# A change to a kernel

A Trainium2 kernel in raw Bass. Each change is traced through the code before it is run; then its result is given, and at the end why.

## The inputs

From the reference program:

~~~python
D_MODEL = 1024
BATCH = 1
SEQ = 512
DEPTH = 2
DEC_BATCH = 8
DEC_SEQ = 8
PAST_LEN = 2048
PAGE_SIZE = 128
HEAD_DIM = 64
A_HEADS = 8
A_KV_HEADS = 2
IDX_HEADS = 8
IDX_DIM = 64
TOPK_MAX = 256
B_HEADS = 8
C_HEADS = 8
C_KV_HEADS = 4
D_FF = 4 * D_MODEL
ROPE_THETA = 10000.0
NORM_EPS = 1e-6
SUBLN_EPS = 1e-5
Q_BLOCK = 128
A_Q_W = A_HEADS * HEAD_DIM
A_KV_W = A_KV_HEADS * HEAD_DIM
IDX_Q_W = IDX_HEADS * IDX_DIM
B_W = B_HEADS * HEAD_DIM
AB_SECTIONS = (A_Q_W, A_KV_W, A_KV_W, IDX_Q_W, IDX_DIM, IDX_HEADS, B_W, B_W, B_W)
AB_IN_W = A_Q_W + 2 * A_KV_W + IDX_Q_W + IDX_DIM + IDX_HEADS + 3 * B_W
AB_OUT_W = A_Q_W + B_W
C_Q_W = C_HEADS * 2 * HEAD_DIM
C_KV_W = C_KV_HEADS * 2 * HEAD_DIM
C_IN_W = C_Q_W + 2 * C_KV_W
kernel_name = 'hybrid_dsa_stickbreak_diffattn_step'
~~~

The reference program's inputs, by name, type and shape:

~~~text
x_prompt: float32 [1, 512, 1024]
x_sample: float32 [8, 8, 1024]
cache_a_k: float32 [1, 160, 128, 2, 64]
cache_a_v: float32 [1, 160, 128, 2, 64]
cache_a_kidx: float32 [1, 160, 128, 64]
cache_b_k: float32 [1, 160, 128, 8, 64]
cache_b_v: float32 [1, 160, 128, 8, 64]
cache_c_k: float32 [1, 160, 128, 4, 128]
cache_c_v: float32 [1, 160, 128, 4, 128]
page_table: int32 [8, 16]
norm_mix_pre: float32 [2, 1024]
norm_mix_post: float32 [2, 1024]
norm_ffn_pre: float32 [2, 1024]
norm_ffn_post: float32 [2, 1024]
w_in_ab: float32 [1, 1024, 2888]
w_out_ab: float32 [1, 1024, 1024]
w_in_c: float32 [1, 1024, 2048]
w_out_c: float32 [1, 1024, 1024]
c_lambda_q1: float32 [1, 64]
c_lambda_k1: float32 [1, 64]
c_lambda_q2: float32 [1, 64]
c_lambda_k2: float32 [1, 64]
c_subln: float32 [1, 128]
w_up: float32 [2, 1024, 4096]
w_down: float32 [2, 4096, 1024]
~~~

## The kernel

This version passes the check below. Parts that the changes do not touch are left out, as marked.

~~~python
import math
from contextlib import ExitStack
import concourse.bass as bass
import numpy as np
from concourse import mybir
F32 = mybir.dt.float32
I32 = mybir.dt.int32
ALU = mybir.AluOpType
ACT = mybir.ActivationFunctionType
AX = mybir.AxisListType
ds = bass.ds
P = 128
D = 1024
KD = D // P
SEQ = 512
NB, NQ = 8, 8
NS = NB * NQ
T = SEQ + NS
TH = T // 2
PAGES = 16
GP = 4
HD = 64
SCALE = HD ** -0.5
BIG = 1.0e30
EPS, SUB_EPS = 1e-6, 1e-5
LAMBDA_INIT = 0.8 - 0.6 * math.exp(-0.3 * 1)
KEYS = PAGES * P
KN = KEYS + NS
KPAD = KEYS + P
TOP_PROMPT, TOP_SAMPLE = 128, 256
HALF = KEYS // 2
IW = HALF + NS
OFF = [0, 128, 384, 768]
PW = 1280
N_AB, N_C, N_UP, N_OUT = 18, 12, 32, 8
RING = 4
G_AB = 0
G_OUT0 = G_AB + N_AB
G_UP0 = G_OUT0 + N_OUT
G_DN0 = G_UP0 + N_UP
G_C = G_DN0 + N_UP
G_OUT1 = G_C + N_C
G_UP1 = G_OUT1 + N_OUT
G_DN1 = G_UP1 + N_UP
G_ALL = G_DN1 + N_UP
O_AB = 0
O_OUT0 = O_AB + N_AB
O_UP0 = O_OUT0 + N_OUT
O_DN0 = O_UP0 + N_UP
O_C = O_DN0 + KD
O_OUT1 = O_C + N_C
O_UP1 = O_OUT1 + N_OUT
O_DN1 = O_UP1 + N_UP
CONST = [("ones", 128), ("ident", 128), ("rot", 128), ("zeros", 128), ("cos", T), ("sin", T),
         ("tri", 128), ("strict", 128), ("mask_i", NS), ("mask_b", NB // 2 * NS), ("mask_c", NB * NS),
         ("expand", 128), ("qmask", NS), ("sel_a", 64), ("sel_b", 64), ("sel_c", 64),
         ("kvmask", 2), ("bmask", 4),
         ("coef", 2), ("topk", 4), ("topk_neg", 4)]
COFF = {}
CW = 0
# ... lines 61 to 63 left out
def constants():
    c = np.zeros((P, CW), np.float32)
    def put(name, value):
        c[:value.shape[0], COFF[name]:COFF[name] + value.shape[1]] = value
# ... lines 68 to 77 left out
    pos = np.concatenate([np.arange(SEQ), np.tile(np.arange(KEYS, KEYS + NQ), NB)]).astype(np.float32)
# ... lines 79 to 104 left out
def trunk(nc, x_t, weights, w_v_ab, w_v_c, gains, subln, lambdas, const, pages, kidx, kv_ab, kv_c,
          y_t, ak_t, ik_t, bk_t, v_ab, ck_t, v_c):
    with ExitStack() as ctx:
        def sb(name, width, dt=F32):
            return ctx.enter_context(nc.sbuf_tensor(name, [P, width], dt))
        def sem(name):
            return ctx.enter_context(nc.semaphore(name))
        n_phys = kidx.shape[0]
        cst = sb("cst", CW)
        C = {n: cst[:, COFF[n]:COFF[n] + w] for n, w in CONST}
# ... lines 115 to 117 left out
        hs = sb("hs", KD * T)[:].rearrange("p (c t) -> p c t", c=KD)
        wr0 = sb("wring", RING * D)
        wring = wr0[:].rearrange("p (r k m) -> p r k m", r=RING, k=KD)
        ptab = ctx.enter_context(nc.sbuf_tensor("ptab", [1, NB * PAGES], I32))
        isel = sb("isel", 16, I32)
        arena = sb("arena", 33768)
# ... lines 124 to 127 left out
        def area(start, width):
            return arena[:, start:start + width]
        U = area(0, 32 * T).rearrange("p (c t) -> p c t", c=32)
        FB0 = 32 * T
        fb = area(FB0, KD * T).rearrange("p (c t) -> p c t", c=KD)
        RNG0 = 23528
        KVR = 4
        GW = GP * 640
        kv_ring = area(RNG0, KVR * GW).rearrange("p (s x) -> p s x", s=KVR)
        norm0 = sb("norm", 4 * T)
        sqs = norm0[:, 0:2 * T].rearrange("p (s t) -> p s t", s=2)
        rstd = norm0[:, 2 * T:3 * T]
        acc = norm0[:, 3 * T:4 * T]
        rope_t = sqs[:, 0]
        IK, IQ, AQ, AK, BQ, BK = 0, 1, 5, 9, 10, 14
        N_I = IQ + 4
        USES0 = 2 * NB
        VW = 648
# ... lines 146 to 152 left out
        wv = area(RNG0 + 2 * GW, KD * 640).rearrange("p (k w) -> p k w", k=KD)
        qc = area(0, 12 * T).rearrange("p (c t) -> p c t", c=12)
        vc0 = 12 * T
        vtc = area(vc0, 5 * 512).rearrange("p (t w) -> p t w", t=5)
        trc = vc0 + 5 * 512
        wvc = area(trc, KD * 512).rearrange("p (k w) -> p k w", k=KD)
        ps = [ctx.enter_context(nc.psum_tensor(f"ps{i}", [P, 1024], F32)) for i in range(4)]
        loads, loads0 = sem("loads"), sem("loads0")
        x_landed = [sem(f"x_landed{i}") for i in range(KD // 2)]
        acc_ready, stat_done, sqx_ready = sem("acc_ready"), sem("stat_done"), sem("sqx_ready")
        sq0_ready, sq0_used = sem("sq0_ready"), sem("sq0_used")
        wv_landed = sem("wv_landed")
        w_landed = [sem(f"w_landed{i}") for i in range(RING)]
        w_used = sem("w_used")
        dense_out = sem("dense_out")
        rot_done, rope_done = sem("rot_done"), sem("rope_done")
        rope_read = sem("rope_read")
        sq_ready, sq_used = sem("sq_ready"), sem("sq_used")
        rstd_ready = sem("rstd_ready")
        half_done, acc_half, stat_half, rstd_half = sem("half_done"), sem("acc_half"), sem("stat_half"), sem("rstd_half")
        relu_sq = sem("relu_sq")
        vtok_ready, vtok_out = sem("vtok_ready"), sem("vtok_out")
        ready0 = sem("ready0")
        ptab_landed = sem("ptab_landed")
        kidx_landed = [sem(f"kidx_landed{p}") for p in range(NB // 2)]
        kidx_landed_pool = [sem(f"kidx_landed_pool{p}") for p in range(2)]
        kv_landed = [sem(f"kv_landed{i}") for i in range(KVR)]
        kv_free = [sem(f"kv_free{i}") for i in range(KVR)]
        stored = sem("stored")
        h_ready, x_ready = sem("h_ready"), sem("x_ready")
# ... lines 183 to 189 left out
        PH = {"I": {n: sem(f"pI_{n}") for n in ("qk", "read", "soft")}}
# ... lines 191 to 193 left out
        SM = {}
# ... lines 195 to 202 left out
        UNITS_A, UNITS_AB, STEPS_AB = 16, 32, 38
        ROT_A = 8
# ... lines 205 to 211 left out
        UNITS_C, STEPS_C = 32, 36
# ... lines 213 to 218 left out
        def heads_turned(t):
            return [(0, 1)] if unit_ab(t)[4] <= 1 else [(0,), (1,)]
        def rounds_to(t):
            return sum(len(heads_turned(x)) for x in range(t))
        def uses_k0(p):
            return 4 * p - 2 if p else 0
        def uses_v0(p):
            return 4 * p + 4 if p < NB // 2 - 1 else USES0 - 2
# ... lines 227 to 229 left out
        def uses_k(b):
            return USES0 + (2 * b - 1 if b else 0)
        def uses_v(b):
            return USES0 + (2 * b + 2 if b < NB - 1 else 2 * NB - 1)
        UNITS_OF = {"C": [(r, i) for r in range(2) for i in range(4)]}
# ... lines 235 to 265 left out
        UNITS_I = [(2 * it + r, i) for it in range(2) for r in range(2) for i in range(1, 4)]
        AT_NEW = 11
        ORDER_I = "P0 P1 P2 S0 P3 P4 P5 S1 P6 P7 P8 S2 P9 P10 N S3 P11".split()
        SEL_W = [IW] + [(i + 1) * P for i in range(1, 4)]
        SEL_AT = [sum(SEL_W[:j]) for j in range(5)]
# ... lines 271 to 273 left out
        eq_p, cum_p, out_p = (area(512 * j, 512) for j in range(3))
        assert KPAD + 704 <= N_I * T
        cnt, sgn, kk, thr_b, keep_f, above, rest = (selw[:, 4 * j:4 * j + 4] for j in range(7))
        init_s = selw[:, 40:41]
        other = selw[:, 41:42]
        cand_i, thr_i, bit_i, keep_i = (isel[:, 4 * j:4 * j + 4] for j in range(4))
        SPLIT = [2, 1, 2, 1]
        SQ_BASE = [sum(KD + SPLIT[x] for x in range(c)) for c in range(4)]
        HALF_BASE = [sum(SPLIT[:c]) for c in range(4)]
        OPENED = [2 * c for c in range(4)]
        def thalf(ap, h):
            return ap[..., h * TH:(h + 1) * TH]
        block = ctx.enter_context(nc.Block())
        def load_index_keys(eng, p, s, h, landed_sem):
            for g in range(PAGES // 2):
                t = p * 2 * PAGES + s * PAGES + h * 8 + g
                page = eng.value_load(ptab[0:1, t:t + 1], min_val=0, max_val=n_phys - 1)
                eng.dma_start(kx[s][64 * h:64 * h + 64, p * 1024 + g * P:p * 1024 + (g + 1) * P],
                              kidx[ds(page, 1)].rearrange("o d t -> (o d) t")).then_inc(landed_sem, 16)
        def load_slot(eng, slot, source, width, v, at, n):
            pages_of = []
# ... lines 295 to 300 left out
            for pp, page in enumerate(pages_of):
                eng.dma_start(kv_ring[:, slot, pp * width:(pp + 1) * width],
                              source[v, ds(page, 1)].rearrange("o p x -> (o p) x")).then_inc(kv_landed[slot], 16)
        def load_pair(eng, mine, v, p, n):
            for g in range(4):
# ... lines 306 to 308 left out
        def load_layer0(eng, mine):
            load_pair(eng, mine, 0, 0, 0)
            with eng.Fori(1, NB // 2) as p:
                load_pair(eng, mine, 0, p, p * 4 - 2)
                load_pair(eng, mine, 1, p - 1, p * 4)
            load_pair(eng, mine, 1, NB // 2 - 1, USES0 - 2)
        def load_batch(eng, mine, v, b, n):
            for g in mine:
                load_slot(eng, g, kv_c, 512, v, b * PAGES + g * GP, n)
        def load_layer1(eng, mine):
            with eng.Fori(1, NB) as b:
                load_batch(eng, mine, 0, b, b * 2 + (USES0 - 1))
                load_batch(eng, mine, 1, b - 1, b * 2 + USES0)
            load_batch(eng, mine, 1, NB - 1, USES0 + 2 * NB - 1)
        @block.sync
        def _(sp):
            n0 = COFF["rot"]
            sp.dma_start(cst[:, 0:n0], const[:, 0:n0]).then_inc(loads0, 16)
            sp.dma_start(gain[:], gains).then_inc(loads0, 16)
            sp.dma_start(ptab[:], pages).then_inc(ptab_landed, 16)
            for k in range(0, KD, 2):
                sp.dma_start(xs[:, k:k + 2], x_t[:, k:k + 2]).then_inc(x_landed[k // 2], 16)
            sp.wait_ge(x_landed[2], 16)
            sp.dma_start(cst[:, n0:CW], const[:, n0:CW]).then_inc(loads, 16)
            sp.dma_start(small[:, 8:9], subln).then_inc(loads, 16)
            sp.dma_start(pen_p[:, 0:256], lambdas.rearrange("(o n) -> o n", o=1).broadcast_to([P, 256])).then_inc(loads, 16)
            sp.wait_ge(ptab_landed, 16)
            for p in range(NB // 2):
                for h in range(2):
                    load_index_keys(sp, p, 0, h, kidx_landed[p])
            sp.dma_start(wv, w_v_ab).then_inc(wv_landed, 16)
            load_layer0(sp, (0, 2))
            load_batch(sp, (0, 2), 0, 0, USES0)
            sp.wait_ge(w_used, G_C)
            sp.dma_start(wvc, w_v_c).then_inc(wv_landed, 16)
            load_layer1(sp, (0, 2))
            for h in range(2):
                for k in range(0, KD, 2):
                    sp.wait_ge(x_ready, 6 * KD + KD * h + k + 2)
                    sp.dma_start(thalf(y_t[:, k:k + 2], h), thalf(xs[:, k:k + 2], h)).then_inc(stored, 16)
            sp.wait_ge(stored, 112 + 128)
            sp.wait_ge(ik_stored, 16)
        @block.gpsimd
        def _(pool):
            def stream(g0, g1):
                def block(g, slot):
                    pool.wait_ge(w_used, g - (RING - 1))
                    src = weights[g] if isinstance(g, int) else weights[ds(g, 1)].rearrange("o p x -> (o p) x")
                    pool.dma_start(wring[:, slot], src.rearrange("p (k m) -> p k m", k=KD)).then_inc(w_landed[slot], 16)
                rounds = (g1 - g0) // RING
                with pool.Fori(0, rounds) as n:
                    for r in range(RING):
                        block(n * RING + (g0 + r), (g0 + r) % RING)
                for g in range(g0 + rounds * RING, g1):
                    block(g, g % RING)
            for r in range(RING):
                if r:
                    pool.wait_ge(x_landed[(2, 3, 3)[r - 1]], 16)
                pool.dma_start(wring[:, r], weights[r].rearrange("p (k m) -> p k m", k=KD)).then_inc(w_landed[r], 16)
            pool.wait_ge(ptab_landed, 16)
            for p, h in ((0, 0), (0, 1), (1, 0), (1, 1)):
# ... lines 370 to 375 left out
                pool.tensor_tensor(sqs[:, j % 2], sqs[:, j % 2], C["sin"], ALU.mult)
                pool.drain()
                pool.tensor_tensor(x, x, sqs[:, j % 2], ALU.add).then_inc(rope_done, 1)
                pool.drain()
            load_layer0(pool, (1, 3))
            pool.wait_ge(PH["AB"]["pv"], 2 * UNITS_AB)
            stream(G_OUT0, G_OUT0 + RING)
            load_batch(pool, (1, 3), 0, 0, USES0)
            stream(G_OUT0 + RING, G_OUT1 + RING)
            load_layer1(pool, (1, 3))
            stream(G_OUT1 + RING, G_ALL)
        def halves(t):
            return t[:].rearrange("p (h x) -> p h x", h=2)[:, :, 0:TH]
        def two(ap):
            return ap.rearrange("p (h x) -> p h x", h=2)
        @block.tensor
        def _(pe):
# ... lines 393 to 399 left out
            def norm_stats(ni, tokens=False):
                pe.wait_ge(acc_ready, ni)
                for t in range(5 if tokens else 0):
                    m = P if t < 4 else NS
                    pe.matmul(ps[3][0:m, 900 + t:901 + t], acc[:, t * P:t * P + m], C["ones"][:, 0:1], start=True, stop=True)
                for h in range(2):
                    mm = pe.matmul(ps[3][:, h * 512:h * 512 + TH], C["ones"], acc[:, h * TH:(h + 1) * TH], start=True, stop=True)
                mm.then_inc(stat_done, 1)
            def output(g, o, gstat, ostat, inp, sub, static, h0=None, u0=None):
                if not static or ostat >= 2:
                    pe.wait_ge(dense_out, o - 1)
# ... lines 411 to 423 left out
            def output_half(g, o, h, inp, sub=1, h0=None, inside=None):
                if h == 0:
                    pe.wait_ge(dense_out, o - 1)
                for b in range(sub):
                    slot = (g + b) % RING
                    if h == 0:
                        pe.wait_ge(w_landed[slot], landed(g, g, b))
                    for k in range(KD):
                        if h0 is not None:
                            pe.wait_ge(h_ready, h0 + KD * h + k + 1)
                        mm = pe.matmul(ps[o % 2][:, h * 512:h * 512 + TH], wring[:, slot, k], thalf(inp[:, b * KD + k], h),
                                       start=(b == 0 and k == 0), stop=(b == sub - 1 and k == KD - 1))
                        if h == 0 and b == sub - 1 and k == KD - 1:
                            mm.then_inc(half_done, 1)
                        if h == 1 and k == KD - 1:
                            mm.then_inc(w_used, 1)
                        if inside and b == 0 and k == 4:
                            inside()
            def half_stats(c, h):
                pe.wait_ge(acc_half, 2 * c + h + 1)
                pe.matmul(ps[3][:, h * 512:h * 512 + TH], C["ones"], thalf(acc, h), start=True, stop=True).then_inc(stat_half, 1)
            def closing(c, g0, o0, inp, sub=1, u0=None):
                first = KD - SPLIT[c]
                dense(g0, o0, first, inp, sub=sub, peel=2 if u0 is not None else 0, u0=u0)
                for j in range(first, KD):
                    output_half(g0 + j * sub, o0 + j, 0, inp, sub)
                for j in range(first, KD):
                    output_half(g0 + j * sub, o0 + j, 1, inp, sub, inside=(lambda: half_stats(c, 0)) if j == first else None)
            def opening(c, g0, o0):
                h0 = KD + 2 * KD * c
                output_half(g0, o0, 0, hs, h0=h0, inside=lambda: half_stats(c, 1))
                output_half(g0 + 1, o0 + 1, 0, hs)
                output_half(g0, o0, 1, hs, h0=h0)
                output_half(g0 + 1, o0 + 1, 1, hs)
            def landed(g, gstat, b):
                if isinstance(g, int):
                    return 16 * ((g + b) // RING + 1)
                return g[0] * (g[1] // RING * 16) + 16 * ((gstat + b) // RING + 1)
            def dense(g0, o0, n_out, inp, sub=1, peel=0, after=None, h0=None, u0=None):
                per = 4 if sub == 1 else 2
                rounds = (n_out - peel) // per
                left = n_out - peel - rounds * per
                def straight(j0, j1):
                    for j in range(j0, j1):
                        output(g0 + j * sub, o0 + j, g0 + j * sub, o0 + j, inp, sub, True,
                               h0 if j == 0 else None, u0 if j == 0 else None)
                        if after:
                            after(j, j, True)
                straight(0, peel)
                if rounds == 0:
                    straight(peel, n_out)
                    return
                with pe.Fori(0, rounds) as i:
                    for j in range(peel, peel + per):
                        output((i, per * sub), i * per + (o0 + j), g0 + j * sub, o0 + j, inp, sub, False)
                        if after:
                            after(i * per + j, j, False)
                straight(n_out - left, n_out)
            def rotate(o0, r0, src):
                def rot(j, jstat, static):
                    if static and jstat == 0:
                        return
                    pe.wait_ge(dense_out, j + o0)
                    if not static or r0 + jstat >= 2:
                        pe.wait_ge(rope_done, j + (r0 - 1))
                    for h in range(2):
                        mm = pe.matmul(ps[2][:, h * 512:h * 512 + TH], C["rot"],
                                       src[:, jstat - 1, h * TH:(h + 1) * TH] if static
                                       else src[:, ds(j - 1, 1), h * TH:(h + 1) * TH].rearrange("p o t -> p (o t)"),
                                       start=True, stop=True)
                    mm.then_inc(rot_done, 1)
                return rot
# ... lines 496 to 510 left out
            def i_prompt(k):
                chunk, i = UNITS_I[k]
                w = (i + 1) * P
                k += k >= AT_NEW
                if k >= 2:
                    pe.wait_ge(rope_done, N_I)
                    pe.wait_ge(PH["I"]["read"], k - 1)
                for s in range(2):
                    rows = slice(64 * s, 64 * s + 64)
                    pe.matmul(ps[k % 2][:, s * 512:s * 512 + w], qk[rows, IQ + chunk, i * P:(i + 1) * P],
                              qk[rows, IK, 0:w], start=True, stop=True).then_inc(PH["I"]["qk"], 1)
# ... lines 522 to 687 left out
            def turn_a(p, g):
                turn(p, g, s_a, sm["prob"], sm["turn_b"], p * 5 + g)
# ... lines 690 to 744 left out
                    q_sums(t - 2)
            pick(3)
            pe.wait_ge(SM["ab"]["done"], 4)
            def block_tail(layer, g_out, o_out, g_up, o_up, g_dn, o_dn):
                closing(2 * layer, g_out, o_out, hs)
                opening(2 * layer, g_up, o_up)
                def up_stats(j, jstat, static):
                    if static and jstat == 0:
                        norm_stats(2 * layer + 1)
                dense(g_up + 2, o_up + 2, N_UP - 2, hs, peel=2, after=up_stats)
                closing(2 * layer + 1, g_dn, o_dn, U, sub=4, u0=N_UP * layer)
            block_tail(0, G_OUT0, O_OUT0, G_UP0, O_UP0, G_DN0, O_DN0)
            rotate_c = rotate(O_C, 10, qc)
            def after_c(j, jstat, static):
                if j == 0:
                    norm_stats(2, tokens=True)
# ... lines 761 to 767 left out
            pe.wait_ge(vtok_out, 10)
            pe.wait_ge(dense_out, O_C + N_C)
            cph, sm = PH["C"], SM["c"]
            def p_scores(n):
# ... lines 772 to 886 left out
        def _(act):
            def rstd_of(ni, tokens=False):
                act.wait_ge(stat_done, ni)
                if tokens:
                    act.activation(small[:, 24:28], ps[3][:, 900:904], ACT.Ln, bias=eps, scale=1.0 / D)
                    act.activation(small[0:NS, 28:29], ps[3][0:NS, 904:905], ACT.Ln, bias=eps[0:NS], scale=1.0 / D)
                act.activation(two(rstd[:, 0:T]), halves(ps[3]), ACT.Ln, bias=eps, scale=1.0 / D)
                act.drain()
                if tokens:
                    act.activation(small[:, 24:28], small[:, 24:28], ACT.Exp, scale=-0.5)
                    act.activation(small[0:NS, 28:29], small[0:NS, 28:29], ACT.Exp, scale=-0.5)
                act.activation(rstd[:, 0:T], rstd[:, 0:T], ACT.Exp, scale=-0.5).then_inc(rstd_ready, 1)
# ... lines 899 to 914 left out
            def gained(c, h, k0, k1):
                for k in range(k0, k1):
                    act.wait_ge(x_ready, 2 * KD * c + KD * h + k + 1)
                    g = KD * (2 * c + 2) + k
                    act.activation(thalf(hs[:, k], h), thalf(xs[:, k], h), ACT.Copy, scale=gain[:, g:g + 1]).then_inc(h_ready, 1)
            def squared(h):
                for k in range(KD):
                    act.activation(thalf(fb[:, k], h), thalf(xs[:, k], h), ACT.Square).then_inc(sqx_ready, 1)
            def closing(c, g0, sub=1):
                first = KD - SPLIT[c]
                for j in range(first):
                    act.wait_ge(w_used, g0 + (j + 1) * sub)
                    if j >= 2:
                        act.wait_ge(sq_used, SQ_BASE[c] + j - 1)
                    act.activation(two(sqs[:, j % 2]), halves(ps[j % 2]), ACT.Square).then_inc(sq_ready, 1)
                    act.activation(two(fb[:, j]), halves(ps[j % 2]), ACT.Copy).then_inc(dense_out, 1)
                def part(j, h):
                    if h == 0:
                        act.wait_ge(half_done, HALF_BASE[c] + OPENED[c] + j - first + 1)
                        act.wait_ge(sq_used, SQ_BASE[c] + j - 1)
                    else:
                        act.wait_ge(w_used, g0 + (j + 1) * sub)
                    z = ps[j % 2][:, h * 512:h * 512 + TH]
                    act.activation(thalf(sqs[:, j % 2], h), z, ACT.Square).then_inc(sq_ready, 1)
                    op = act.activation(thalf(fb[:, j], h), z, ACT.Copy)
                    if h == 1:
                        op.then_inc(dense_out, 1)
                for j in range(first, KD):
                    part(j, 0)
                for j in range(first, KD - 1):
                    part(j, 1)
                factor(c, 0)
                early = 4 if SPLIT[c] == 2 else KD
                if c < 3:
                    gained(c, 0, 0, early)
                    if SPLIT[c] == 1:
                        squared(0)
                part(KD - 1, 1)
                if c < 3:
                    gained(c, 0, early, KD)
                factor(c, 1)
                if c < 3:
                    if SPLIT[c] == 2:
                        squared(0)
                    gained(c, 1, 0, KD)
                    squared(1)
            def outputs(g0, o0, n_out, dst, func, after, scaled=0):
                for j in range(n_out):
                    act.wait_ge(w_used, g0 + j + 1)
                    act.activation(two(dst[:, j]), halves(ps[(o0 + j) % 2]), func, scale=SCALE if j < scaled else 1.0).then_inc(dense_out, 1)
                    if j == 2:
                        after()
            def i_prompt(k):
                w = (UNITS_I[k][1] + 1) * P
                at = k + (k >= AT_NEW)
                act.wait_ge(PH["I"]["qk"], 2 * at + 2)
                if k == 0:
                    act.wait_ge(rope_done, N_I)
                if k >= 2:
                    act.wait_ge(PH["I"]["soft"], k - 1)
                z = s_i[:, k % 2].rearrange("p (s x) -> p s x", s=2)[:, :, 0:w]
                psv = ps[at % 2][:].rearrange("p (s x) -> p s x", s=2)[:, :, 0:w]
                act.activation(z, psv, ACT.Relu, scale=SCALE).then_inc(PH["I"]["read"], 1)
            def i_sample(p):
                act.wait_ge(i_qk, 8 * p + 8)
                for s in range(2):
                    act.activation(relu8[2 * p + s][:, 0:HALF], ps[2 + s][:], ACT.Relu, scale=SCALE).then_inc(i_relu, 1)
            def i_new():
                act.wait_ge(PH["I"]["qk"], 2 * AT_NEW + 2)
# ... lines 984 to 1155 left out
            def tail(layer, g_out, o_out, g_up, o_up, g_dn, o_dn):
                closing(2 * layer, g_out)
                if layer == 0:
                    act.wait_ge(stored, 64)
                    act.wait_ge(ik_stored, 16)
                else:
                    act.wait_ge(stored, 112)
                outputs(g_up, o_up, N_UP, U, ACT.Relu, lambda: rstd_of(2 * layer + 1))
                closing(2 * layer + 1, g_dn, sub=4)
            tail(0, G_OUT0, O_OUT0, G_UP0, O_UP0, G_DN0, O_DN0)
            outputs(G_C, O_C, N_C, qc, ACT.Copy, lambda: rstd_of(2, tokens=True), scaled=8)
            act.wait_ge(rope_done, 22)
            act.wait_ge(vtok_out, 10)
            act.dma_start(ck_t, qc[:, 8:12, :]).then_inc(stored, 16)
# ... lines 1170 to 1172 left out
            def p_exp(n):
                body, chunk, i, u, w = unit_c(n)
                act.wait_ge(cph["max"], n + 1)
                if n >= 2:
                    act.wait_ge(cph["turned"], n - 1)
# ... lines 1178 to 1181 left out
            def p_turn_out(n):
                body, chunk, i, u, w = unit_c(n)
                act.wait_ge(cph["turned"], n + 1)
                if n >= 2:
                    act.wait_ge(cph["pv"], n - 1)
                act.activation(tp_c[:, u, 0:w], ps[1][:, 0:w], ACT.Copy).then_inc(cph["turn_out"], 1)
            def c_keys_out(b, g):
                n = b * 5 + g
# ... lines 1190 to 1242 left out
        def _(dve):
# ... lines 1244 to 1260 left out
            def squares_on(c, j):
                dve.wait_ge(sq_ready, SQ_BASE[c] + SPLIT[c] + j + 1)
                dve.tensor_tensor(thalf(acc, 1), thalf(acc, 1), thalf(sqs[:, j % 2], 1), ALU.add).then_inc(sq_used, 1)
                dve.drain()
                if j == KD - 1:
                    dve.sem_inc(acc_half, 1)
            def post_norm(c, h, k0, k1):
                dve.wait_ge(rstd_half, 2 * c + h + 1)
                for k in range(k0, k1 + 1):
                    if k < k1:
                        g = KD * (2 * c + 1) + k
                        dve.scalar_tensor_tensor(thalf(fb[:, k], h), thalf(fb[:, k], h), gain[:, g:g + 1], thalf(rstd, h), ALU.mult, ALU.mult)
                    if k > k0:
                        x = thalf(xs[:, k - 1], h)
                        dve.tensor_tensor(x, x, thalf(fb[:, k - 1], h), ALU.add).then_inc(x_ready, 1)
                    dve.drain()
            def closing(c):
                squares(c)
                if SPLIT[c] == 2:
                    squares_on(c, KD - 2)
                    post_norm(c, 0, 0, 4)
                    squares_on(c, KD - 1)
                    post_norm(c, 0, 4, KD)
                else:
                    post_norm(c, 0, 0, KD)
                    squares_on(c, KD - 1)
                post_norm(c, 1, 0, KD)
                if c < 3:
                    dve.wait_ge(sqx_ready, 2 * KD * (c + 1))
                    dve.tensor_reduce(acc, fb.rearrange("p c t -> p t c"), AX.X, ALU.add).then_inc(acc_ready, 1)
            def rotate(n, n0, r0, dst):
                with dve.Fori(0, n) as j:
                    dve.wait_ge(rot_done, j + (r0 + 1))
                    x = dst[:, ds(j + n0, 1)].rearrange("p o t -> p (o t)")
                    dve.tensor_tensor(two(rope_t), halves(ps[2]), two(C["sin"]), ALU.mult)
                    dve.tensor_tensor(x, x, C["cos"], ALU.mult)
                    dve.drain()
                    dve.tensor_tensor(x, x, rope_t, ALU.add).then_inc(rope_done, 1)
                    dve.drain()
            def token_major(v0, dst, width):
                for t in range(5):
                    m = P if t < 4 else NS
                    dve.wait_ge(vtok_ready, v0 + t + 1)
                    dve.tensor_scalar(dst[0:m, t, 0:width], ps[2 + t % 2][0:m, 0:width], small[0:m, 24 + t:25 + t], None,
                                      ALU.mult).then_inc(vtok_out, 1)
            def square(layer, n0):
                dve.wait_ge(rstd_ready, 2 * layer + 2)
                with dve.Fori(0, N_UP) as j:
                    dve.wait_ge(dense_out, j + (n0 + 1))
                    u = U[:, ds(j, 1)].rearrange("p o t -> p (o t)")
                    dve.tensor_tensor(u, u, rstd[:, 0:T], ALU.mult)
                    dve.drain()
                    dve.tensor_tensor(u, u, u, ALU.mult).then_inc(relu_sq, 1)
            def i_prompt(k):
                chunk, i = UNITS_I[k]
                w = (i + 1) * P
                dve.wait_ge(PH["I"]["read"], k + 1 + (k >= AT_NEW))
                acc = pen_p[:, OFF[i]:OFF[i] + w]
                for s in range(2):
                    op = dve.scalar_tensor_tensor(acc, s_i[:, k % 2, s * 512:s * 512 + w], vt[:, i, 640 + 2 * chunk + s:641 + 2 * chunk + s],
                                                  acc, ALU.mult, ALU.add)
                    if s == 0:
                        dve.drain()
                op.then_inc(PH["I"]["soft"], 1)
                dve.drain()
# ... lines 1326 to 1553 left out
            def scan(lo, hi):
                rev = e_b[:, hi - 1:lo - 1 if lo else None:-1]
                dve.tensor_tensor_scan(rev, rev, rev, e_b[:, hi:hi + 1] if hi < KN else 0.0, ALU.add, ALU.bypass)
                dve.drain()
# ... lines 1558 to 1567 left out
            def weigh(p):
                dve.wait_ge(sm["pv"], p * 4 + 4)
                dve.scalar_tensor_tensor(om[:, 0:P].rearrange("p (n d) -> p n d", n=2), ps[3][:, 512:576].unsqueeze(1).broadcast_to([P, 2, 64]),
                                         small[:, 20 + p % 2:21 + p % 2], C["kvmask"].unsqueeze(2).broadcast_to([P, 2, 64]), ALU.mult, ALU.mult)
                for e in range(2):
                    dve.tensor_tensor(om[:, P * (e + 1):P * (e + 2)].rearrange("p (n d) -> p n d", n=2),
                                      ps[3][:, 576 + P * e:576 + P * (e + 1)].rearrange("p (n d) -> p n d", n=2),
                                      C["bmask"][:, 2 * e:2 * e + 2].unsqueeze(2).broadcast_to([P, 2, 64]), ALU.mult)
                dve.drain()
                dve.sem_inc(sm["weighed"], 1)
            def pair_out(p):
                dve.wait_ge(sm["picked"], p + 1)
                for e in range(2):
                    tok = p * 16 + SEQ + 8 * e
                    dve.tensor_copy(hs[:, 0:4, tok:tok + 8], ps[3][:, 512 + 32 * e:544 + 32 * e].rearrange("p (c q) -> p c q", c=4))
                tok = p * 16 + SEQ
                dve.tensor_copy(hs[:, 4:8, tok:tok + 16], ps[3][:, 576:640].rearrange("p (c q) -> p c q", c=4)).then_inc(sm["done"], 1)
                dve.drain()
# ... lines 1586 to 1618 left out
                    soft_plus(p, 1)
                    scan(1056, KN)
                if q == 6 and p < 4:
                    scan(0, 1056)
            weigh(3)
            pair_out(3)
            def tail(layer, o_up):
                closing(2 * layer)
                square(layer, o_up)
                closing(2 * layer + 1)
                dve.drain()
            tail(0, O_UP0)
            dve.wait_ge(rstd_ready, 3)
            for name in ("cos", "sin"):
                dve.tensor_tensor(C[name], C[name], rstd[:, 0:T], ALU.mult)
            dve.drain()
            rotate(12, 0, 10, qc)
            dve.memset(vtc[64:128, 4, :], 0.0)
# ... lines 1637 to 1643 left out
            def p_max(n):
# ... lines 1645 to 1649 left out
                dve.drain()
                dve.tensor_reduce(st_c[:, u, 0:2], both[:, :, 0:w], AX.X, ALU.max, negate=True).then_inc(cph["max"], 1)
            def p_mix(n):
                body, chunk, i, u, w = unit_c(n)
# ... lines 1654 to 1742 left out
            c_out(NB - 1)
            sub_scale(3)
            dve.wait_ge(sub_rstd, 5)
            z = hs[:, :, SEQ:T]
            dve.scalar_tensor_tensor(z, z, small[:, 9:10], sub_b[1][:, 0:512].rearrange("p (c t) -> p c t", c=KD),
                                     ALU.mult, ALU.mult).then_inc(sub_done, 1)
            tail(1, O_UP1)
def kernel(x_prompt, x_sample, cache_a_k, cache_a_v, cache_a_kidx, cache_b_k, cache_b_v, cache_c_k, cache_c_v,
           page_table, norm_mix_pre, norm_mix_post, norm_ffn_pre, norm_ffn_post, w_in_ab, w_out_ab, w_in_c, w_out_c,
           c_lambda_q1, c_lambda_k1, c_lambda_q2, c_lambda_k2, c_subln, w_up, w_down):
    import concourse.bacc as bacc
    from concourse.bass_utils import run_bass_kernel_spmd
    def flat(a, *shape):
        return np.asarray(a).reshape(shape)
    order = np.concatenate([np.concatenate([np.arange(64) + 64 * h, np.arange(64) + 64 * (h + 4)]) for h in range(4)])
    w_ab = flat(w_in_ab, D, -1)
    a_q, a_k, a_v, i_q, i_k, i_w, b_q, b_k, b_v = np.split(w_ab, np.cumsum([512, 128, 128, 512, 64, 8, 512, 512]), axis=1)
    cols_ab = np.concatenate([i_k, i_w, np.zeros((D, 56), np.float32), i_q, a_q[:, order], a_k, b_q, b_k], axis=1)
    w_c = flat(w_in_c, D, -1)
    out_ab = flat(w_out_ab, D, D)
    out_ab = np.concatenate([out_ab[:512][order], out_ab[512:]])
    up, down = np.asarray(w_up), np.asarray(w_down)
    def blocks(w):
        k, n = w.shape
        return w.reshape(k // D, KD, P, n // P, P).transpose(3, 0, 2, 1, 4).reshape(-1, P, D)
    weights = np.concatenate([blocks(w) for w in (cols_ab, out_ab, up[0], down[0], w_c[:, :1536], flat(w_out_c, D, D), up[1], down[1])])
    def by_row(w):
        return np.ascontiguousarray(w.reshape(KD, P, -1).transpose(1, 0, 2))
    x = np.concatenate([flat(x_prompt, SEQ, D), flat(x_sample, NS, D)])
    ak, av, ki = np.asarray(cache_a_k)[0], np.asarray(cache_a_v)[0], np.asarray(cache_a_kidx)[0]
    bk, bv, ck, cv = (np.asarray(c)[0] for c in (cache_b_k, cache_b_v, cache_c_k, cache_c_v))
    n = ak.shape[0]
    gains = np.stack([np.asarray(g)[layer] for layer in range(2) for g in (norm_mix_pre, norm_mix_post, norm_ffn_pre, norm_ffn_post)])
    keys_ab = np.concatenate([ak.reshape(n, P, 1, P), bk.reshape(n, P, 4, P)], axis=2).transpose(0, 3, 2, 1).reshape(n, P, 640)
    values_ab = np.concatenate([av.reshape(n, P, P), bv.reshape(n, P, 512)], axis=2)
    arrays = {
        "x_t": x.T.reshape(KD, P, T).transpose(1, 0, 2),
        "weights": weights,
        "w_v_ab": by_row(np.concatenate([a_v, b_v], axis=1)),
        "w_v_c": by_row(w_c[:, 1536:]),
        "gains": gains.reshape(8, KD, P).transpose(2, 0, 1).reshape(P, 64),
        "subln": flat(c_subln, P, 1),
        "lambdas": np.concatenate([flat(v, HD) for v in (c_lambda_q1, c_lambda_k1, c_lambda_q2, c_lambda_k2)]),
        "const": constants(),
        "pages": flat(page_table, 1, NB * PAGES),
        "kidx": ki.transpose(0, 2, 1),
        "kv_ab": np.stack([keys_ab, values_ab]),
        "kv_c": np.stack([ck.reshape(n, P, 4, P).transpose(0, 3, 2, 1).reshape(n, P, 512), cv.reshape(n, P, 512)]),
    }
    outs = {"y_t": (P, KD, T), "ak_t": (P, T), "ik_t": (64, T), "bk_t": (P, 4, T), "v_ab": (T, 640),
            "ck_t": (P, 4, T), "v_c": (T, 512)}
    nc = bacc.Bacc("TRN2", target_bir_lowering=False, num_devices=1)
    arrays = {f"in_{k}": np.ascontiguousarray(v) for k, v in arrays.items()}
    ins = [nc.dram_tensor(k, v.shape, mybir.dt.from_np(v.dtype), kind="ExternalInput").ap() for k, v in arrays.items()]
    res = [nc.dram_tensor(f"out_{k}", s, F32, kind="ExternalOutput").ap() for k, s in outs.items()]
    trunk(nc, *ins, *res)
    got = run_bass_kernel_spmd(nc, [arrays], core_ids=[0]).results[0]
    y, ak_n, ik_n, bk_n, v_n, ck_n, vc_n = (got[f"out_{k}"] for k in outs)
    def tokens(a):
        return a.transpose(2, 1, 0).reshape(T, -1)
    y = tokens(y)
    rows = [(ak_n.T, (2, HD)), (v_n[:, :P], (2, HD)), (ik_n.T, (HD,)), (tokens(bk_n), (8, HD)), (v_n[:, P:], (8, HD)),
            (tokens(ck_n), (4, 2 * HD)), (vc_n, (4, 2 * HD))]
    prompt = [np.ascontiguousarray(a[:SEQ]).reshape(1, 1, SEQ, *s) for a, s in rows]
    sample = [np.ascontiguousarray(a[SEQ:]).reshape(1, NB, NQ, *s) for a, s in rows]
    return (np.ascontiguousarray(y[:SEQ]).reshape(1, SEQ, D), np.ascontiguousarray(y[SEQ:]).reshape(NB, NQ, D),
            *prompt, *sample)
~~~

## The check

Each version is built for the chip and then run in the instruction-level simulator with its race detector on. The run must end, and the outputs must be finite and agree with the reference within bounds. A version can fail by a data race, a semaphore race, a deadlock, NaN or inf, wrong values, a read of memory that it has not written, or a refusal by the build. The simulator fills memory that was never written with NaN and refuses most reads of bytes that still belong to an earlier tile. The race detector takes semaphore waits and drains, with what follows from them, as order. Queue order serves between TensorE's matmuls and transposes, except in the row-tile case below; on another engine it does not order a compute instruction's write after an earlier compute instruction's read, whatever the distance. It also counts as data races, when nothing orders them, two engines on one PSUM bank and 32-partition quadrant, reads included; two matmuls from different row tiles of one tiling mode into one bank and quadrant; and two Pool instructions in which different Q7 cores both read or both write the same 16 partitions, the cores being counted from each operand's start partition. A wait on an engine's compute instruction covers its earlier compute instructions. Most reads of SBUF or PSUM bytes last written under another tensor's name are refused, padding included.

## Change 1, to the kernel above

~~~diff
--- before.py
+++ after.py
@@ -33,6 +33,8 @@
 OFF = [0, 128, 384, 768]
 PW = 1280
 N_AB, N_C, N_UP, N_OUT = 18, 12, 32, 8
+UP_PAIRS = (N_UP - 2) // 2
+P1, P2, P6, P3, P4, P5, P7 = range(7)
 RING = 4
 G_AB = 0
 G_OUT0 = G_AB + N_AB
@@ -46,11 +48,11 @@
 O_AB = 0
 O_OUT0 = O_AB + N_AB
 O_UP0 = O_OUT0 + N_OUT
-O_DN0 = O_UP0 + N_UP
+O_DN0 = O_UP0 + 2
 O_C = O_DN0 + KD
 O_OUT1 = O_C + N_C
 O_UP1 = O_OUT1 + N_OUT
-O_DN1 = O_UP1 + N_UP
+O_DN1 = O_UP1 + 2
 CONST = [("ones", 128), ("ident", 128), ("rot", 128), ("zeros", 128), ("cos", T), ("sin", T),
          ("tri", 128), ("strict", 128), ("mask_i", NS), ("mask_b", NB // 2 * NS), ("mask_c", NB * NS),
          ("expand", 128), ("qmask", NS), ("sel_a", 64), ("sel_b", 64), ("sel_c", 64),
@@ -134,6 +136,12 @@
         KVR = 4
         GW = GP * 640
         kv_ring = area(RNG0, KVR * GW).rearrange("p (s x) -> p s x", s=KVR)
+        TC0 = FB0 + KD * T
+        tc = area(TC0, 16 * TH).rearrange("p (n k t) -> p n k t", n=4, k=4)
+        SC0 = TC0 + 16 * TH
+        sc = area(SC0, 3072).rearrange("p (u n k m) -> p u n k m", u=2, n=3, k=4)
+        part_a, part_b = area(SC0 + 3072, TH), area(SC0 + 3072 + TH, TH)
+        part_c = area(SC0 + 3072 + 2 * TH, 2 * TH).rearrange("p (n t) -> p n t", n=2)
         norm0 = sb("norm", 4 * T)
         sqs = norm0[:, 0:2 * T].rearrange("p (s t) -> p s t", s=2)
         rstd = norm0[:, 2 * T:3 * T]
@@ -156,7 +164,9 @@
         vtc = area(vc0, 5 * 512).rearrange("p (t w) -> p t w", t=5)
         trc = vc0 + 5 * 512
         wvc = area(trc, KD * 512).rearrange("p (k w) -> p k w", k=KD)
-        ps = [ctx.enter_context(nc.psum_tensor(f"ps{i}", [P, 1024], F32)) for i in range(4)]
+        ps_all = ctx.enter_context(nc.psum_tensor("ps", [P, 4096], F32))
+        ps = [ps_all[:, i * 1024:(i + 1) * 1024] for i in range(4)]
+        banks = ps_all[:].rearrange("p (b x) -> p b x", b=8)[:, :, 0:TH]
         loads, loads0 = sem("loads"), sem("loads0")
         x_landed = [sem(f"x_landed{i}") for i in range(KD // 2)]
         acc_ready, stat_done, sqx_ready = sem("acc_ready"), sem("stat_done"), sem("sqx_ready")
@@ -171,6 +181,8 @@
         rstd_ready = sem("rstd_ready")
         half_done, acc_half, stat_half, rstd_half = sem("half_done"), sem("acc_half"), sem("stat_half"), sem("rstd_half")
         relu_sq = sem("relu_sq")
+        w_sums, h_sums = sem("w_sums"), sem("h_sums")
+        prod, kept_1, merged, scaled = sem("prod"), sem("kept_1"), sem("merged"), sem("scaled")
         vtok_ready, vtok_out = sem("vtok_ready"), sem("vtok_out")
         ready0 = sem("ready0")
         ptab_landed = sem("ptab_landed")
@@ -277,10 +289,13 @@
         init_s = selw[:, 40:41]
         other = selw[:, 41:42]
         cand_i, thr_i, bit_i, keep_i = (isel[:, 4 * j:4 * j + 4] for j in range(4))
+        SCALED_AT = [(), (), (0, 1)] + [(j - 1,) for j in range(3, UP_PAIRS)]
         SPLIT = [2, 1, 2, 1]
         SQ_BASE = [sum(KD + SPLIT[x] for x in range(c)) for c in range(4)]
         HALF_BASE = [sum(SPLIT[:c]) for c in range(4)]
         OPENED = [2 * c for c in range(4)]
+        def quad(ap, k, h):
+            return ap[:, 4 * k:4 * k + 4, h * TH:(h + 1) * TH]
         def thalf(ap, h):
             return ap[..., h * TH:(h + 1) * TH]
         block = ctx.enter_context(nc.Block())
@@ -338,6 +353,7 @@
                     load_index_keys(sp, p, 0, h, kidx_landed[p])
             sp.dma_start(wv, w_v_ab).then_inc(wv_landed, 16)
             load_layer0(sp, (0, 2))
+            sp.wait_ge(w_used, G_DN0)
             load_batch(sp, (0, 2), 0, 0, USES0)
             sp.wait_ge(w_used, G_C)
             sp.dma_start(wvc, w_v_c).then_inc(wv_landed, 16)
@@ -379,9 +395,9 @@
                 pool.drain()
             load_layer0(pool, (1, 3))
             pool.wait_ge(PH["AB"]["pv"], 2 * UNITS_AB)
-            stream(G_OUT0, G_OUT0 + RING)
+            stream(G_OUT0, G_DN0 + RING)
             load_batch(pool, (1, 3), 0, 0, USES0)
-            stream(G_OUT0 + RING, G_OUT1 + RING)
+            stream(G_DN0 + RING, G_OUT1 + RING)
             load_layer1(pool, (1, 3))
             stream(G_OUT1 + RING, G_ALL)
         def halves(t):
@@ -455,6 +471,46 @@
                 output_half(g0 + 1, o0 + 1, 0, hs)
                 output_half(g0, o0, 1, hs, h0=h0)
                 output_half(g0 + 1, o0 + 1, 1, hs)
+            def product(bank, w, x):
+                for k in range(4):
+                    mm = pe.matmul(bank, w[:, k], x[:, k], start=(k == 0), stop=(k == 3))
+                return mm
+            def pair(layer, n, g, o):
+                s0, s1 = g % RING, (g + 1) % RING
+                first = n % UP_PAIRS == 0
+                pe.wait_ge(w_landed[s0], 16 * (g // RING + 1))
+                if first:
+                    pe.wait_ge(dense_out, o + 1)
+                if n:
+                    pe.wait_ge(kept_1, n)
+                product(banks[:, P1], wring[:, s0, 0:4], quad(hs, 0, 0)).then_inc(prod, 1)
+                pe.wait_ge(w_sums, 4 * n + 1)
+                if first:
+                    pe.wait_ge(h_sums, 4 * layer + 1)
+                if n:
+                    pe.wait_ge(merged, 5 * n - 1)
+                product(banks[:, P5], sc[:, n % 2, 0], tc[:, 0]).then_inc(prod, 1)
+                pe.wait_ge(w_sums, 4 * n + 2)
+                if first:
+                    pe.wait_ge(dense_out, o + 2)
+                    pe.wait_ge(h_sums, 4 * layer + 3)
+                product(banks[:, P6], sc[:, n % 2, 1], tc[:, 1]).then_inc(prod, 1)
+                pe.wait_ge(w_sums, 4 * n + 3)
+                if n % UP_PAIRS == 2:
+                    pe.wait_ge(rstd_ready, 2 * layer + 2)
+                product(banks[:, P7], wring[:, s1, 0:4], tc[:, 2]).then_inc(prod, 1)
+                product(banks[:, P2], wring[:, s0, 4:8], quad(hs, 1, 0)).then_inc(prod, 1)
+                if first:
+                    pe.wait_ge(h_sums, 4 * layer + 4)
+                product(banks[:, P4], wring[:, s1, 4:8], tc[:, 3]).then_inc(prod, 1)
+                pe.wait_ge(w_sums, 4 * n + 4)
+                if n:
+                    pe.wait_ge(merged, 5 * n)
+                for k in range(4):
+                    mm = pe.matmul(banks[:, P3], sc[:, n % 2, 2, k], hs[:, 4 + k, TH:T], start=(k == 0), stop=(k == 3))
+                    if k == 0:
+                        mm.then_inc(w_used, 2)
+                mm.then_inc(prod, 1)
             def landed(g, gstat, b):
                 if isinstance(g, int):
                     return 16 * ((g + b) // RING + 1)
@@ -748,10 +804,12 @@
             def block_tail(layer, g_out, o_out, g_up, o_up, g_dn, o_dn):
                 closing(2 * layer, g_out, o_out, hs)
                 opening(2 * layer, g_up, o_up)
-                def up_stats(j, jstat, static):
-                    if static and jstat == 0:
+                for j in range(UP_PAIRS):
+                    pair(layer, layer * UP_PAIRS + j, g_up + 2 + 2 * j, o_up)
+                    if j == 1:
+                        pe.wait_ge(merged, 5 * (layer * UP_PAIRS + j) + 2)
                         norm_stats(2 * layer + 1)
-                dense(g_up + 2, o_up + 2, N_UP - 2, hs, peel=2, after=up_stats)
+                pe.wait_ge(merged, 5 * UP_PAIRS * (layer + 1))
                 closing(2 * layer + 1, g_dn, o_dn, U, sub=4, u0=N_UP * layer)
             block_tail(0, G_OUT0, O_OUT0, G_UP0, O_UP0, G_DN0, O_DN0)
             rotate_c = rotate(O_C, 10, qc)
@@ -958,6 +1016,26 @@
                         squared(0)
                     gained(c, 1, 0, KD)
                     squared(1)
+            def up_outputs(layer, g0, o0):
+                for j in range(2):
+                    act.wait_ge(w_used, g0 + j + 1)
+                    act.activation(two(U[:, j]), halves(ps[(o0 + j) % 2]), ACT.Copy).then_inc(dense_out, 1)
+                def squared_pair(m):
+                    act.wait_ge(scaled, layer * (UP_PAIRS + 1) + m + 1)
+                    act.activation(U[:, 2 * m:2 * m + 2], U[:, 2 * m:2 * m + 2], ACT.Square).then_inc(relu_sq, 2)
+                for j in range(UP_PAIRS):
+                    n = layer * UP_PAIRS + j
+                    act.wait_ge(prod, 7 * n + 1)
+                    if n:
+                        act.wait_ge(merged, 5 * n - 2)
+                    act.activation(part_a, banks[:, P1], ACT.Copy).then_inc(kept_1, 1)
+                    if j == 2:
+                        rstd_of(2 * layer + 1)
+                    for m in SCALED_AT[j]:
+                        if m >= 1:
+                            squared_pair(m - 1)
+                for m in range(UP_PAIRS - 2, UP_PAIRS + 1):
+                    squared_pair(m)
             def outputs(g0, o0, n_out, dst, func, after, scaled=0):
                 for j in range(n_out):
                     act.wait_ge(w_used, g0 + j + 1)
@@ -1160,7 +1238,7 @@
                     act.wait_ge(ik_stored, 16)
                 else:
                     act.wait_ge(stored, 112)
-                outputs(g_up, o_up, N_UP, U, ACT.Relu, lambda: rstd_of(2 * layer + 1))
+                up_outputs(layer, g_up, o_up)
                 closing(2 * layer + 1, g_dn, sub=4)
             tail(0, G_OUT0, O_OUT0, G_UP0, O_UP0, G_DN0, O_DN0)
             outputs(G_C, O_C, N_C, qc, ACT.Copy, lambda: rstd_of(2, tokens=True), scaled=8)
@@ -1285,9 +1363,13 @@
                     post_norm(c, 0, 0, KD)
                     squares_on(c, KD - 1)
                 post_norm(c, 1, 0, KD)
-                if c < 3:
-                    dve.wait_ge(sqx_ready, 2 * KD * (c + 1))
-                    dve.tensor_reduce(acc, fb.rearrange("p c t -> p t c"), AX.X, ALU.add).then_inc(acc_ready, 1)
+            def sum_squares(c):
+                dve.wait_ge(sqx_ready, 2 * KD * (c + 1))
+                dve.tensor_tensor(fb[:, 0:4], fb[:, 0:4], fb[:, 4:8], ALU.add)
+                dve.drain()
+                dve.tensor_tensor(fb[:, 0:2], fb[:, 0:2], fb[:, 2:4], ALU.add)
+                dve.drain()
+                dve.tensor_tensor(acc, fb[:, 0], fb[:, 1], ALU.add).then_inc(acc_ready, 1)
             def rotate(n, n0, r0, dst):
                 with dve.Fori(0, n) as j:
                     dve.wait_ge(rot_done, j + (r0 + 1))
@@ -1303,14 +1385,61 @@
                     dve.wait_ge(vtok_ready, v0 + t + 1)
                     dve.tensor_scalar(dst[0:m, t, 0:width], ps[2 + t % 2][0:m, 0:width], small[0:m, 24 + t:25 + t], None,
                                       ALU.mult).then_inc(vtok_out, 1)
-            def square(layer, n0):
-                dve.wait_ge(rstd_ready, 2 * layer + 2)
-                with dve.Fori(0, N_UP) as j:
-                    dve.wait_ge(dense_out, j + (n0 + 1))
-                    u = U[:, ds(j, 1)].rearrange("p o t -> p (o t)")
-                    dve.tensor_tensor(u, u, rstd[:, 0:T], ALU.mult)
+            def weight_sums(n, g):
+                s0, s1 = g % RING, (g + 1) % RING
+                a11, a12, a21, a22 = wring[:, s0, 0:4], wring[:, s0, 4:8], wring[:, s1, 0:4], wring[:, s1, 4:8]
+                s_1, s_2, s_4 = (sc[:, n % 2, i] for i in range(3))
+                dve.wait_ge(w_landed[s0], 16 * (g // RING + 1))
+                dve.wait_ge(w_landed[s1], 16 * ((g + 1) // RING + 1))
+                dve.tensor_tensor(s_1, a21, a22, ALU.add).then_inc(w_sums, 1)
+                dve.drain()
+                dve.tensor_tensor(s_2, s_1, a11, ALU.subtract).then_inc(w_sums, 1)
+                dve.tensor_tensor(a21, a11, a21, ALU.subtract).then_inc(w_sums, 1)
+                dve.drain()
+                dve.tensor_tensor(s_4, a12, s_2, ALU.subtract).then_inc(w_sums, 1)
+            def token_sums(layer):
+                h0 = KD + 4 * KD * layer
+                b11, b12, b21, b22 = quad(hs, 0, 0), quad(hs, 0, 1), quad(hs, 1, 0), quad(hs, 1, 1)
+                dve.wait_ge(h_ready, h0 + KD + 4)
+                dve.tensor_tensor(tc[:, 0], b12, b11, ALU.subtract).then_inc(h_sums, 1)
+                dve.wait_ge(h_ready, h0 + 2 * KD)
+                dve.tensor_tensor(tc[:, 2], b22, b12, ALU.subtract).then_inc(h_sums, 1)
+                dve.drain()
+                dve.tensor_tensor(tc[:, 1], tc[:, 2], b11, ALU.add).then_inc(h_sums, 1)
+                dve.drain()
+                dve.tensor_tensor(tc[:, 3], b21, tc[:, 1], ALU.subtract).then_inc(h_sums, 1)
+            def scale_pair(layer, o0, m):
+                if m == 0:
+                    dve.wait_ge(rstd_ready, 2 * layer + 2)
+                    dve.wait_ge(dense_out, o0 + 2)
+                u = U[:, 2 * m:2 * m + 2]
+                dve.scalar_tensor_tensor(u, u, 0.0, rstd[:, 0:T].unsqueeze(1).broadcast_to([P, 2, T]), ALU.max, ALU.mult).then_inc(scaled, 1)
+            def up_pairs(layer, g0, o0):
+                for j in range(UP_PAIRS):
+                    n = layer * UP_PAIRS + j
+                    out = U[:, 2 * j + 2:2 * j + 4]
+                    dve.wait_ge(kept_1, n + 1)
+                    dve.wait_ge(prod, 7 * n + 3)
+                    dve.tensor_tensor(part_b, part_a, banks[:, P6], ALU.add).then_inc(merged, 1)
                     dve.drain()
-                    dve.tensor_tensor(u, u, u, ALU.mult).then_inc(relu_sq, 1)
+                    dve.wait_ge(prod, 7 * n + 4)
+                    dve.tensor_tensor(part_c, part_b.unsqueeze(1).broadcast_to([P, 2, TH]), banks[:, P5:P7 + 1], ALU.add).then_inc(merged, 1)
+                    if j + 1 < UP_PAIRS:
+                        weight_sums(n + 1, g0 + 2 * j + 4)
+                    dve.drain()
+                    dve.wait_ge(prod, 7 * n + 5)
+                    dve.tensor_tensor(out[:, 0, 0:TH], part_a, banks[:, P2], ALU.add).then_inc(merged, 1)
+                    for m in SCALED_AT[j]:
+                        scale_pair(layer, o0, m)
+                    dve.wait_ge(prod, 7 * n + 6)
+                    dve.tensor_tensor(two(out[:, 1]), part_c[:, 1:2].broadcast_to([P, 2, TH]), banks[:, P4:P5 + 1], ALU.add).then_inc(merged, 1)
+                    dve.wait_ge(prod, 7 * n + 7)
+                    dve.tensor_tensor(out[:, 0, TH:T], part_c[:, 0], banks[:, P3], ALU.add).then_inc(merged, 1)
+                    dve.drain()
+                    if j == 0:
+                        sum_squares(2 * layer)
+                for m in range(UP_PAIRS - 1, UP_PAIRS + 1):
+                    scale_pair(layer, o0, m)
             def i_prompt(k):
                 chunk, i = UNITS_I[k]
                 w = (i + 1) * P
@@ -1622,12 +1751,16 @@
                     scan(0, 1056)
             weigh(3)
             pair_out(3)
-            def tail(layer, o_up):
+            def tail(layer, g_up, o_up):
                 closing(2 * layer)
-                square(layer, o_up)
+                weight_sums(layer * UP_PAIRS, g_up + 2)
+                token_sums(layer)
+                up_pairs(layer, g_up, o_up)
                 closing(2 * layer + 1)
-                dve.drain()
-            tail(0, O_UP0)
+                if layer == 0:
+                    sum_squares(1)
+                dve.drain()
+            tail(0, G_UP0, O_UP0)
             dve.wait_ge(rstd_ready, 3)
             for name in ("cos", "sin"):
                 dve.tensor_tensor(C[name], C[name], rstd[:, 0:T], ALU.mult)
@@ -1746,7 +1879,7 @@
             z = hs[:, :, SEQ:T]
             dve.scalar_tensor_tensor(z, z, small[:, 9:10], sub_b[1][:, 0:512].rearrange("p (c t) -> p c t", c=KD),
                                      ALU.mult, ALU.mult).then_inc(sub_done, 1)
-            tail(1, O_UP1)
+            tail(1, G_UP1, O_UP1)
 def kernel(x_prompt, x_sample, cache_a_k, cache_a_v, cache_a_kidx, cache_b_k, cache_b_v, cache_c_k, cache_c_v,
            page_table, norm_mix_pre, norm_mix_post, norm_ffn_pre, norm_ffn_post, w_in_ab, w_out_ab, w_in_c, w_out_c,
            c_lambda_q1, c_lambda_k1, c_lambda_q2, c_lambda_k2, c_subln, w_up, w_down):
~~~

### Trace

1. The hunks in diff order.
- Constants: `UP_PAIRS` = 15; the bank order P1, P2, P6, P3, P4, P5, P7 = 0..6; `O_DN0`, `O_DN1` = `O_UP` + 2.
- Arena: new `tc`, `sc`, `part_a`, `part_b`, `part_c` behind `fb`.
- PSUM: one tensor of 4096 columns, with `ps[i]` and `banks` as views.
- Semaphores `w_sums`, `h_sums`, `prod`, `kept_1`, `merged`, `scaled`.
- `SCALED_AT`, `quad`.
- SP: `sp.wait_ge(w_used, G_DN0)` before `load_batch(sp, (0, 2), 0, 0, USES0)`.
- Pool: the batch-0 load moves behind `stream(G_OUT0, G_DN0 + RING)`.
- PE: `product`, `pair`; the up projection becomes 15 pairs of seven products.
- ACT: `up_outputs`. DVE: `sum_squares`, `weight_sums`, `token_sums`, `scale_pair`, `up_pairs`; `tail` calls them.

2. Is the algebra right? With A the weights and B the tokens: s_1 = a21+a22, s_2 = s_1-a11, s_3 = a11-a21 (over a21), s_4 = a12-s_2. `tc` holds b12-b11, T2 = (b22-b12)+b11, b22-b12 and b21-T2. `part_b` = P1+P6; `part_c[0]` = part_b+P5, `part_c[1]` = part_b+P7, since `banks[:, P5:P7 + 1]` is banks 5 and 6. The outputs are P1+P2, part_c[0]+P3, part_c[1]+P4 and part_c[1]+P5. With the sign of the fourth token sum flipped, this is the seven-product form. The values agree.

3. Are PSUM banks reused safely? For n=1, P1 waits `kept_1` 1 (ACT has read bank 0). P5 waits `merged` 4, the fourth merge of pair 0, which read banks 4 and 5; it also covers banks 1, 2 and 6. P3 waits `merged` 5, for bank 3. In the first pair `dense_out` o+1 frees banks 0 and 1, and o+2 precedes P6 in bank 2. The statistics go to banks 6 and 7 after `merged` 5*1+2 = 7, when P7 of pair 1 has been read. P7 of pair 2 then waits for `rstd_ready`. No bank conflict is found. Each new DVE operand pair has at most one PSUM input, which the Trainium skill's PSUM page requires.

4. Can the engines wait in a ring at pair 2? PE issues P1, P5, P6, then stops before P7 until `rstd_ready`. ACT needs only `prod` 15 and `merged` 8 for `part_a`, then runs `rstd_of`, whose `stat_done` comes from PE after pair 1. `acc_ready` comes from `sum_squares` after pair 0. `scale_pair` m=0 follows on DVE. At the end ACT squares m = 13, 14, 15, each after DVE has scaled that m. No cycle shows.

5. Is the weight ring released safely? `w_used` rises by 2 at the first matmul of P3. That matmul is behind P4, the last reader of `wring` slot s1, and behind `w_sums` 4n+4, the last DVE read of the slots. A wait on it covers these earlier matmuls. The ring slots are safe. The doubled `sc` is rewritten by `weight_sums(n + 1)` only after `prod` 7n+4, when pair n-1 has finished. That is safe too.

6. Where do the new buffers lie? In columns: `FB0` = 32*576 = 18432, `TC0` = 18432+4608 = 23040, `SC0` = 23040+16*288 = 27648. `part_a` is 30720..31008, `part_b` 31008..31296, `part_c` 31296..31872. The end is below 33768. The KV ring starts at 23528 with slots of 2560:
- slot 0: 23528
- slot 1: 26088
- slot 2: 28648
- slot 3: 31208

A batch load writes four pages of 512, so slot 2 gets 28648..30696 and slot 3 gets 31208..33256. The ring overlaps `tc`, `sc`, `part_b` and `part_c`, and so the loads were delayed.

7. Does the SP delay suffice? `G_DN0` = `G_UP0`+32. The last pair of layer 0 is n=14 with g = `G_UP0`+30, and its `mm.then_inc(w_used, 2)` under `if k == 0` brings the count to `G_DN0`. The matmuls k = 1, 2, 3 of that same P3 come after the increment. They read `sc[:, 0, 2, k]`, because 14 % 2 = 0: columns 27648+1024+128k, that is 28800..29184. Slot 2's first pages cover 28648..29672. A wait on k=0 covers earlier matmuls, not later ones. So SP's DMA into slot 2 is unordered with three PE reads.

8. Does another wait in that path close it? `load_slot` is partly left out. Its arguments are the slot, the source and the use number `USES0`, and the unit's `kv_free` semaphore belongs to attention reads of the ring, which end before the up projection. The printed calls pass nothing tied to `prod` 105 (P3 of pair 14). The diff itself adds the `w_used` wait as the guard.

9. Does the Pool side suffice? The last block of `stream(G_OUT0, G_DN0 + RING)` is g = `G_DN0`+3, with `pool.wait_ge(w_used, g - (RING - 1))`, again `G_DN0`. Then `load_batch(pool, (1, 3), ...)` writes slot 3 over `part_c`. DVE reads `part_c[:, 1:2]` after `prod` 7*14+6 and `part_c[:, 0]` after `prod` 7*14+7 = 105. For P3 of pair 14, PE waits only `merged` 70 and `w_sums` 60, both met without any merge of pair 14. So the count reaches `G_DN0` with DVE's write and reads of `part_c`, and of the tail of `part_b` (31208..31296), possibly still to come. Nothing orders the DMA with them.

10. Do slots 0 and 1 and `part_a` escape? Slots 0 and 1 (to 28136 in use) cover `tc` and parts of S1 and S2, read by matmuls before P3's k=0. `part_a` starts at 30720, past slot 2's 30696. These are closed.

11. Other places. `relu_sq` reaches 32 per layer as 16 increments of 2, matching `u0`. `ps[o % 2]` parity holds: `O_DN0` = 28, `O_C` = 36. `fb` is summed after pair 0, before the down projection overwrites it. `part_a` is rewritten after `merged` 5n-2, its last reader.

12. Weighing. Steps 7 and 9 give two unordered overlaps at the end of layer 0's up projection, both from the early `w_used` increment serving as the release of arena memory. The race detector judges order by semaphores, so elapsed time does not help. Nothing earlier fails in the printed lines. The forecast is a data race, SP's slot 2 load against P3's later reads of `sc`, or Pool's slot 3 load against `part_c`.

Verdict before the run: it fails with a data race (chance of passing: 6 in 100).

### Result

The version failed with a data race.

~~~text
RaceCondition: Single-core race (core 0)
WRITE(arena) without proper synchronization with prior op READ(arena) which is PE instruction #2723, but this WRITE is only synchronized with PE instructions through #2722. The current op is SDMA packets on HWDGE queue of SP (qSPDynamicHW) engines 0,1,2,3,4,5,6,7,8,9,10,11,12,13,14,15 (#207 on engine 0).
Prior Instruction I-8756 :  PE Matmult out=[dt.float32@ps_set+1536:[[4096, 128], [1, 288]]] in=[dt.float32@hs_set+3168:[[4608, 128], [1, 288]], dt.float32@arena_set+28800:[[33768, 128], [1, 128]]] start_tensor_calc=False stop_tensor_calc=False tile_size=(128, 128) tile_position=(0, 0) 
Current Instruction I-2279 :  SP DMACopy out=[dt.float32@arena_set+28648:[[33768, 128], [1, 512]], R64[SP_bcreg0_lo:SP_bcreg0_hi]] in=[dt.float32@in_kv_c_set:R[SP_tmp_2277][[512, 128], [1, 512]], R64[SP_bcreg0_lo:SP_bcreg0_hi]] queue=qSPDynamicHW mode=Copy oob_is_err=True cce_op=AluOpType.bypass single_packet=False ant_dge_precooked=True  update:S[kv_landed2]+=16
~~~

## Trying a fix

Step 7 found this: the write at arena 28648 is SP's slot 2 load, the read at 28800 is P3's k=1 matmul, PE #2723, and the `w_used` increment covers only #2722. Step 9's slot 3 overlap needs the same cure: a wait for pair 14's last merge, `merged` 75, before both loads.

~~~diff
--- before.py
+++ after.py
@@ -354,5 +354,5 @@
             sp.dma_start(wv, w_v_ab).then_inc(wv_landed, 16)
             load_layer0(sp, (0, 2))
-            sp.wait_ge(w_used, G_DN0)
+            sp.wait_ge(merged, 5 * UP_PAIRS)
             load_batch(sp, (0, 2), 0, 0, USES0)
             sp.wait_ge(w_used, G_C)
@@ -397,4 +397,5 @@
             pool.wait_ge(PH["AB"]["pv"], 2 * UNITS_AB)
             stream(G_OUT0, G_DN0 + RING)
+            pool.wait_ge(merged, 5 * UP_PAIRS)
             load_batch(pool, (1, 3), 0, 0, USES0)
             stream(G_DN0 + RING, G_OUT1 + RING)
~~~

The merge that brings `merged` to 75 waits for `prod` 105, so it follows every P3 matmul, and it is DVE's last access to `part_c` in layer 0; those to `part_b` and `sc` come before it. Neither wait can close a ring: pair 14 needs only weight blocks below `G_DN0`, which Pool has already issued. Later increments come from the same engine in order. The main risk is a hidden fault in the down projection, in layer 1 or in left-out lines. Chance of passing: 86 in 100.

The patched version passed the check.

The run confirms the release on `merged` 75, though not on a chip. The patch cures the fault: both loads now follow all P3 reads and layer 0's merges. It gives up the overlap of the loads with the end of pair 14. For SP the last merge is more than slots 0 and 2 need; `prod` 105 would do. No run tested the Pool wait alone, and the message never reported its overlap.

## Why change 1 failed

The deciding rule comes from the check: a wait on an engine's compute instruction covers that instruction and its earlier compute instructions, not later ones. In the passing kernel the load met no such reader: `tc`, `sc` and the parts did not exist.

On a chip nothing orders the pair either. SP issues slot 0's four page loads before slot 2's, and the Trainium skill's DMA page puts HWDGE's first byte at about 0.6 µs, so the three matmuls likely finish first (not run).

The trace in hindsight. Step 7 decided it. Step 10 is false in "cover `tc` and parts of S1 and S2": slots 0 and 1 fill 23528..25576 and 26088..28136, while S2 starts at 28160, so they reach only part of `tc` and S1; S2's last 24 columns lie in slot 2. The conclusion there stands, since P6 reads S2 before P3's k=0. Step 8 rested on the left-out `load_slot` for `kv_free`; the message settles that no such wait ordered the pair. Step 9's second overlap was not reported; in the patched version Pool's own wait for `merged` 75 closes it.

To carry over. When a semaphore that frees a weight ring also guards a load into other memory, check that its increment, or that of another wait before the load, follows the last access to that memory, here the last matmul of P3 and the last merge, not just the last reader of the ring.
